# A change to a kernel

A Trainium2 kernel in Tile for eight cores. Each change is traced through the code before it is run; then its result is given, and at the end why.

## The inputs

From the reference program:

~~~python
D_MODEL = 2048
BATCH = 1
SEQ = 256
DEPTH = 2
CHUNK = 64
Q_BLOCK = 128
N_A = DEPTH // 2
N_B = DEPTH - N_A
PLE_DIM = 256
RMS_EPS = 1e-6
NEG_INF = -1e30
SB_HEAD_DIM = 128
SB_HEADS = D_MODEL // SB_HEAD_DIM
SB_WIDTH = SB_HEADS * SB_HEAD_DIM
QK_NOPE_DIM = 128
QK_ROPE_DIM = 64
V_HEAD_DIM = 128
MLA_HEADS = D_MODEL // V_HEAD_DIM
Q_LORA_RANK = D_MODEL // 4
KV_LORA_RANK = D_MODEL // 4
MLA_WIDTH = MLA_HEADS * V_HEAD_DIM
QK_HEAD_DIM = QK_NOPE_DIM + QK_ROPE_DIM
ROPE_THETA = 10000.0
DEPTH_2 = 1
MIX_WIDTH = D_MODEL
ATTN_WIDTH = MIX_WIDTH // 2
CONV_WIDTH = MIX_WIDTH - ATTN_WIDTH
N_HEADS = 8
HEAD_DIM = ATTN_WIDTH // N_HEADS
QK_DIM = HEAD_DIM // 2
CONV_K = 3
D_FF = ((8 * D_MODEL + 3 * 256 - 1) // (3 * 256)) * 256
N_BUCKETS = 32
MAX_DISTANCE = 128
NORM_EPS = 1e-6
SUBLN_EPS = 1e-5
IN_COLS = 3 * ATTN_WIDTH + 3 * CONV_WIDTH
_drawn_inputs = setup_float32
def setup_float32(seed=0):
    out = dict(first_inputs(seed))
    for name, value in second_inputs(seed + 1).items():
        if name != "x":
            out[name + "_2"] = value
    return out
def setup_float32(seed=0):
    import zlib
    import numpy as np
    out = dict(_drawn_inputs(seed))
    spreads = {}
    factors = {'lambda_q2_2': 8.0,
     'lambda_k2_2': 8.0,
     'subln_gain_2': 31.068,
     'conv_norm_gain_2': 22.538,
     'norm_ffn_post_2': 2.675,
     'lambda_q1_2': 64.0,
     'lambda_k1_2': 8.0}
    for name, (base, spread) in spreads.items():
        noise = np.random.default_rng([zlib.crc32(name.encode()), seed]).standard_normal(out[name].shape)
        drawn = base * np.exp(spread * noise) if base else spread * noise
        out[name] = __import__('jax').numpy.asarray(drawn.astype(out[name].dtype))
    for name, factor in factors.items():
        out[name] = (out[name] * factor).astype(out[name].dtype)
    return out
def setup_inputs():
    return {k: jnp.asarray(v).astype(jnp.bfloat16) for k, v in setup_float32(0).items()}
~~~

## The kernel

This version passes the check below. Parts that the changes do not touch are left out, as marked.

~~~python
import math
import ml_dtypes
import numpy as np
import concourse.bass as bass
from concourse import mybir
BF = mybir.dt.bfloat16
F32 = mybir.dt.float32
ALU = mybir.AluOpType
ACT = mybir.ActivationFunctionType
AX = mybir.AxisListType
ALL8 = ("core_a", "core_b", "hbm")
GROUPS = [list(range(8))]
NEG = -1e30
D = 2048
T = 256
EPS = 1e-6
# ... lines 17 to 41 left out
def const_tables():
    bf = ml_dtypes.bfloat16
    i = np.arange(128)
    ident = np.eye(128)
# ... lines 46 to 49 left out
    dup64 = (i[:, None] % 64 == i[None, :] % 64).astype(np.float64)
    same32 = (i[:, None] % 32 == i[None, :] % 32) / 2048.0
    cb = np.concatenate([neg_u, mask_a, mask_b, anti, dup64, same32], axis=1).astype(bf)
# ... lines 53 to 58 left out
    cf = np.concatenate([np.concatenate([cos] * 4, axis=0), np.concatenate([-sin, sin, -sin, sin], axis=0)], axis=1)
# ... lines 60 to 62 left out
    pt = np.zeros((8, 128, 2), np.float32)
# ... lines 64 to 74 left out
class Exchange:
# ... lines 76 to 79 left out
    def send(self, dst, src, **how):
        sem = self.cc.sems[self.n]
        self.n += 1
        inc = self.cc.remote_dma_broadcast_einops(dst, src, remote_sem=sem, **how)
        self.cc.wait_inc(sem, inc, acquire=[dst])
# ... lines 85 to 90 left out
HALF = "R p f -> S p R f"
ROW = "R p f -> S (R p) f"
def body(tc, nc, ins, outs, es):
    G, SY = nc.gpsimd, nc.sync
    V, S, PE = [InOrder(tc, e) for e in (nc.vector, nc.scalar, nc.tensor)]
    def load(out, in_, **how):
        tc.keep_in_program_order(SY.dma_start(out=out, in_=in_, **how))
    cst = es.enter_context(tc.sbuf_pool(name="cst", bufs=1))
    wp = es.enter_context(tc.sbuf_pool(name="wp", bufs=9))
    agp = es.enter_context(tc.sbuf_pool(name="agp", bufs=5))
    act = es.enter_context(tc.sbuf_pool(name="act", bufs=1))
    tmp = es.enter_context(tc.sbuf_pool(name="tmp", bufs=2))
    psp = es.enter_context(tc.psum_pool(name="psp", bufs=7))
    psw = es.enter_context(tc.psum_pool(name="psw", bufs=1))
    def ps(shape=(128, 256), dt=F32):
        return psp.tile(list(shape), dt, tag="ps", name="ps")
    def t1k(dt=F32, tag="t1k", bufs=8):
        return tmp.tile([128, 256], dt, tag=tag, name=tag, bufs=bufs)
    def b1k(tag, bufs=3):
        return t1k(BF, tag, bufs)
# ... lines 111 to 114 left out
    cf_d = nc.inline_tensor(cf_np, name="cf_tab")
    sel_d = nc.inline_tensor(sel_np, name="sel_tab")
    pt_d = nc.inline_tensor(pt_np, name="pt_tab")
    def vec(ap):
        return ap.rearrange("(c p) -> c p", p=128)
    def wview(ap):
        return ap.rearrange("(c p) n -> p c n", p=128)
    xr = wp.tile([128, 2, D], BF, tag="w", name="xr")
# ... lines 123 to 145 stand in the diff
            load(out=t[:, i * step:(i + 1) * step, :], in_=view[:, i * step:(i + 1) * step, :])
# ... lines 147 to 153 stand in the diff
    load(out=cb[:, 0:2], in_=cbv[:, 0:2])
    neg_u, mask_a, mask_b, anti, dup64, same32b = [cb[:, i, :] for i in range(6)]
# ... lines 156 to 161 stand in the diff
        nonlocal nrow
        eng.dma_start(out=gr[nrow:nrow + n, :], in_=ap)
        off[name] = nrow
        nrow += n
    rows("post0", vec(ins["norm_post"][0]), 2)
    rows("post1", vec(ins["norm_post"][1]), 2)
    rows("pre1", vec(ins["norm_pre"][1]), 16)
    rows("kvn", vec(ins["kv_norm"][:]), 16)
    rows("ffnpost", vec(ins["norm_ffn_post_2"][0]), 16)
    rows("mixpre", vec(ins["norm_mix_pre_2"][0]), 16)
    rows("mixpost", vec(ins["norm_mix_post_2"][0]), 2)
    rows("ffnpre", vec(ins["norm_ffn_pre_2"][0]), 16)
    rows("ffnown", vec(ins["norm_ffn_pre_2"][0])[bass.ds(pid * 2, 2), :], 2, SY)
# ... lines 175 to 181 stand in the diff
    load(out=ptt[:], in_=pt_d[bass.ds(pid, 1), :, :].rearrange("o p k -> (o p) k"))
    sel = cst.tile([8, 256], BF, name="sel")
    G.dma_start(out=sel[:], in_=sel_d[:, :])
    selq, selkv = sel[:, 0:128], sel[:, 128:256]
    lamr = act.tile([128, 4, 64], BF, name="lamr")
    for i, nm in enumerate(("lambda_q1_2", "lambda_k1_2", "lambda_q2_2", "lambda_k2_2")):
        G.dma_start(out=lamr[:, i, :], in_=ins[nm][0].partition_broadcast(128))
    oh = act.tile([32, 384], BF, name="oh")
    G.dma_start(out=oh[:], in_=oh_d[:, :])
    rb = act.tile([32, 1], BF, name="rb")
    G.dma_start(out=rb[:], in_=ins["rel_bias_2"][:, :])
    xo = act.tile([128, 2, 256], BF, name="xo")
    load(out=xo[:], in_=ins["x"][0].rearrange("(b p) n -> p b n", p=128)[:, :, bass.ds(pid * 256, 256)])
    pr = act.tile([128, 2, 2, 256], BF, name="pr")
    load(out=pr[:], in_=ins["p"][:, 0].rearrange("d (b p) n -> p d b n", p=128))
    wpp = act.tile([128, 2, 2, 256], BF, name="wpp")
# ... lines 198 to 203 stand in the diff
        V.memset(cs[:, i:i + 1], val)
    ones = cst.tile([128, 128], BF, name="ones")
    V.memset(ones[:], 1.0)
    neg_1 = cst.tile([128, 128], BF, name="neg_1")
    V.memset(neg_1[:], -1.0)
    ones128 = cst.tile([128, 128], BF, name="ones128")
    V.memset(ones128[:], 1.0 / 128)
    sel2048 = cst.tile([8, 128], BF, name="sel2048")
    V.memset(sel2048[:], 1.0 / 2048)
    sel1024 = cst.tile([8, 128], BF, name="sel1024")
    V.memset(sel1024[:], 1.0 / 1024)
    identf = cst.tile([128, 128], F32, name="identf")
    V.tensor_copy(identf[:], ident)
    def rsqrt(dst, src, scale=1.0, eps=0, ln_scale=None, power=-0.5):
        t = tmp.tile(list(src.shape), F32, tag="ln%d" % src.shape[-1], name="ln", bufs=3)
        S.activation(t[:], src, ACT.Ln, bias=cs[0:src.shape[0], eps:eps + 1], scale=scale)
# ... lines 220 to 225 stand in the diff
        S.activation(t[0:n, :], src, ACT.Exp, scale=-1.0)
        S.activation(t[0:n, :], t[0:n, :], ACT.Ln, bias=1.0)
        S.activation(dst, t[0:n, :], ACT.Exp, scale=-1.0)
    scr = cst.tile([128, 16], BF, name="scr")
    ngate = 0
    def gate(ap):
        nonlocal ngate
# ... lines 233 to 265 stand in the diff
        for i in range(n):
            PE.matmul(p, lhsT=lhsTs[i], rhs=rhss[i], start=start and i == 0, stop=stop and i == n - 1)
    def cols(w, m, n=128):
# ... lines 269 to 280 stand in the diff
    V.tensor_copy(r_a[:], prb[:])
    rq_a = act.tile([128, 256], F32, name="rq_a", tag="rx", bufs=2)
    V.tensor_scalar(rq_a[:], prb[:], 128.0 ** -0.5, None, ALU.mult)
    mm(pqs[1][:], cols(wq, 1), xgs)
    kT = act.tile([128, 2, 256], BF, name="kT", tag="bk")
    qT = act.tile([128, 2, 256], BF, name="qT", tag="bq")
    for h in range(2):
        V.tensor_tensor(kT[:, h], pks[h][:], r_a[:], ALU.mult)
# ... lines 289 to 291 left out
    for h in range(2):
        z = ps((128, 384))
        PE.matmul(z[:, 0:256], lhsT=kT[:, h, 0:128], rhs=qT[:, h, :], start=True, stop=False, skip_group_check=True)
        PE.matmul(z[:, 0:128], lhsT=ident, rhs=mask_a, start=False, stop=True, skip_group_check=True)
        PE.matmul(z[:, 256:384], lhsT=kT[:, h, 128:256], rhs=qT[:, h, 128:256], start=False, stop=False, skip_group_check=True)
        PE.matmul(z[:, 256:384], lhsT=ident, rhs=mask_a, start=False, stop=True, skip_group_check=True)
        na = tmp.tile([128, 384], F32, tag="na", name="na")
# ... lines 299 to 308 left out
    sgs = [t1k(), t1k()]
    V.tensor_tensor(gss[0][:], pgs_[0][:], r_a[:], ALU.mult)
    for h in range(2):
# ... lines 312 to 315 left out
        wT = tmp.tile([128, 384], BF, tag="wT", name="wT")
        S.activation(wT[:], z[:], ACT.Exp)
        wts.append(wT)
    sigmoid(sgs[0][:], gss[0][:])
    mm(pgs_[1][:], cols(wg, 1), xgs)
    V.tensor_tensor(gss[1][:], pgs_[1][:], r_a[:], ALU.mult)
    V.tensor_tensor(sgs[0][:], gss[0][:], sgs[0][:], ALU.mult)
    sigmoid(sgs[1][:], gss[1][:])
    V.tensor_tensor(sgs[1][:], gss[1][:], sgs[1][:], ALU.mult)
    vA = act.tile([128, 2, 256], BF, name="vA", tag="bv")
    for b in range(2):
        p = ps()
# ... lines 328 to 337 stand in the diff
        PE.matmul(p[:, 0:256], lhsT=v[:, 0, h0:h0 + n], rhs=w[:, 0:256], start=True, stop=False, skip_group_check=True)
        PE.matmul(p[:, 128:256], lhsT=v[:, 1, h0:h0 + n], rhs=w[:, 256:384], start=False, stop=True, skip_group_check=True)
    def ag_tile(name):
        return agp.tile([128, 2, 8, 256], BF, tag="ag", name=name)
    def st_tile(name):
        return act.tile([8, 256], BF, name=name, tag="st", bufs=2)
    oAll = ag_tile("oAll")
    ex = Exchange(tc, [oAll[:]], 2)
    oA = act.tile([128, 2, 256], BF, name="oA", tag="bo")
    for h in range(2):
        po = ps()
        pv_out(po, vA, wts[h], h * 128)
        V.tensor_tensor(oA[:, h, :], po[:], sgs[h][:], ALU.mult)
# ... lines 351 to 376 stand in the diff
        return [allt[:, j, rr, :] for rr in range(8)]
    def wcols(w, j, m, n=128):
        return [w[:, 2 * rr + j, m * 128:m * 128 + n] for rr in range(8)]
    pxo = ps((128, 2, 256), BF)
    for m in range(2):
        for b in range(2):
# ... lines 383 to 396 stand in the diff
            S.copy(hp[:, m], p[:])
        return hp
    def pre_gate(y, wpg, rhss, m):
# ... lines 400 to 408 stand in the diff
            PE.matmul(p[:], lhsT=ones[:, 0:1], rhs=sq, start=i == 0, stop=i == len(sqs) - 1)
        return p
    def row_stat(sqs, name):
        p = row_mm(sqs)
        row = act.tile([1, 256], BF, name=name, tag="row", bufs=2)
        S.copy(row[:], p[:])
        return row
    def sum_bc(st, sel_):
        p = ps()
        PE.matmul(p[:], lhsT=sel_, rhs=st[:], start=True, stop=True)
        return p
    def rbc_of(st, sel_, name, ln_scale=None):
        p = sum_bc(st, sel_)
        r = act.tile([128, 256], F32, name=name, tag="rr", bufs=4)
        t = rsqrt(r[:], p[:], ln_scale=ln_scale)
        return r, t
    def rtok_of(st, sel_, name):
        p = ps((128, 2))
        for b in range(2):
            PE.matmul(p[:, b:b + 1], lhsT=st[:, b * 128:(b + 1) * 128], rhs=sel_[:, 0:1], start=True, stop=True)
        r = act.tile([128, 2], F32, name=name)
        rsqrt(r[:], p[:])
        return r
    def out_proj(oall, wo, post, tagname, fill):
        goAll = ag_tile(tagname + "go")
        st = st_tile(tagname + "st1")
        ex = Exchange(tc, [goAll[:], st[:]], 3)
        p = [ps(), ps()]
        for m in range(2):
            mm(p[m][:], wcols(wo, 0, m), chunks(oall, 0), stop=False)
        go = act.tile([128, 2, 256], BF, name="go", tag="go")
        sqs = []
        for m in range(2):
            mm(p[m][:], wcols(wo, 1, m), chunks(oall, 1), start=False)
            sq = b1k("sq")
            V.tensor_scalar(go[:, m, :], p[m][:], gain(post, 1, m), None, ALU.mult)
            ex.send(goAll[:, m], go[:, m], repeat=HALF)
            S.activation(sq[:], p[m][:], ACT.Square)
            sqs.append(sq[:])
        row = row_stat(sqs, tagname + "row1")
        ex.send(st[:], row[:], repeat=ROW)
        ex.close()
        fill()
        return go, goAll, st
    def gate_stage(go, goAll, st, wpg, ypre, hp, x_in, tagname, fill):
        xAll = ag_tile(tagname + "xAll")
        st2 = st_tile(tagname + "st2")
        ex = Exchange(tc, [xAll[:], st2[:]], 3)
# ... lines 457 to 489 stand in the diff
            ex.send(xAll[:, m], xb[:, m], repeat=HALF)
        for m in range(2):
            sq = b1k("sq")
            S.activation(sq[:], xb[:, m], ACT.Square)
            sqs.append(sq[:])
        row = row_stat(sqs, tagname + "row2")
        ex.send(st2[:], row[:], repeat=ROW)
        ex.close()
# ... lines 498 to 549 stand in the diff
    pc = ps()
# ... lines 551 to 661 stand in the diff
        PE.transpose(p[:, 0:128], w[:, 256:384], ident)
        PE.transpose(p[:, 128:256], w[:, 0:128], ident)
        PE.transpose(p[:, 256:384], w[:, 128:256], ident)
        wT = tmp.tile([128, 384], BF, tag="wT", name="wT")
        V.tensor_copy(wT[:], p[:])
        return wT
    scs = []
    for h in range(2):
        s = ps((128, 384))
        scs.append(s)
        hs = slice(h * 64, h * 64 + 64)
        PE.matmul(s[:, 0:256], lhsT=qn[:, h, 128:256], rhs=kn[:, h, :], start=True, stop=False, skip_group_check=True)
        PE.matmul(s[:, 0:256], lhsT=qr[hs, 128:256], rhs=kr[hs, :], start=False, stop=False, skip_group_check=True)
        PE.matmul(s[:, 128:256], lhsT=ident, rhs=mask_b, start=False, stop=True, skip_group_check=True)
# ... lines 676 to 682 stand in the diff
        V.reciprocal(sm[:], sm[:])
# ... lines 684 to 691 stand in the diff
    for h in range(2):
        wT = transpose_w(pbs[h])
        po = ps()
        pv_out(po, vB, wT, h * 128)
# ... lines 696 to 731 stand in the diff
    def xj(w, k):
        return [[w[:, 2 * rr + j, k * 128:(k + 1) * 128] for rr in range(8)] for j in range(2)]
    def proj2(k):
        p = ps()
        for j in range(2):
            mm(p[:], xj(w2[k // 2], k % 2)[j], chunks(x4All, j), start=j == 0, stop=j == 1)
        return p
    pq2, pk2 = ps(), ps()
    for j in range(2):
        mm(pq2[:], xj(w2[0], 0)[j], chunks(x4All, j), start=j == 0, stop=j == 1)
        mm(pk2[:], xj(w2[0], 1)[j], chunks(x4All, j), start=j == 0, stop=j == 1)
    psum4 = sum_bc(st4, sel2048[:])
    r4 = act.tile([128, 256], F32, name="r4", tag="rr", bufs=4)
    ln4 = rsqrt(r4[:], psum4[:])
    r4s = act.tile([128, 256], F32, name="r4s", tag="rx", bufs=2)
    S.activation(r4s[:], ln4[:], ACT.Exp, scale=-0.5, bias=cs[:, 4:5])
    r4q = act.tile([128, 256], F32, name="r4q")
    S.activation(r4q[:], ln4[:], ACT.Exp, scale=-1.0)
    scale2(3)
# ... lines 751 to 758 left out
    scs = []
# ... lines 760 to 778 left out
    for lo, hi, j in ((256, 384, 1), (0, 256, 0)):
# ... lines 780 to 797 left out
    ex = Exchange(tc, [acAll[:], st5[:]], 3)
# ... lines 799 to 826 left out
    ex = Exchange(tc, [mAll[:], st6[:]], 3)
# ... lines 828 to 833 left out
    rc, _ = rbc_of(st5, sel1024[:], "rc")
    mb = act.tile([128, 2, 256], BF, name="mb", tag="mb")
    mix = act.tile([128, 2, 256], F32, name="mix")
    sqs = []
# ... lines 838 to 847 left out
    for m in range(2):
        V.tensor_tensor(mix[:, m], pc2[m][:], rc[:], ALU.mult)
        V.tensor_tensor(mix[:, m], pa[m][:], mix[:, m], ALU.add)
        sq = b1k("sq")
# ... lines 852 to 860 left out
    load(out=wgf[2][:, :, 192:256], in_=vuf[:, :, 640:704])
# ... lines 862 to 874 left out
    r6, _ = rbc_of(st6, sel2048[:], "r6")
# ... lines 876 to 880 left out
    for lo, n in ((0, 1), (1, 1), (2, 2), (4, 4)):
# ... lines 882 to 888 left out
    ex = Exchange(tc, [st7[:], x5t[:]], 2)
    x5 = act.tile([128, 2, 256], F32, name="x5", tag="res", bufs=2)
    sqs = []
    for m in range(2):
        V.scalar_tensor_tensor(x5[:, m, :], mix[:, m, :], gain("mixpost", 1, m), r6[:], ALU.mult, ALU.mult)
        V.tensor_tensor(x5[:, m], x5[:, m], x4[:, m], ALU.add)
        sq = b1k("sq")
# ... lines 896 to 899 left out
    def unit(w, lo, n=128):
# ... lines 901 to 923 left out
    r5, _ = rbc_of(st7, sel2048[:], "r5")
# ... lines 925 to 930 left out
    gh5 = t1k()
    V.tensor_tensor(gh5[0:64, :], ptl[0:64, :], r5[0:64, :], ALU.mult)
    u5 = t1k()
    S.copy(u5[0:64, :], ptl[64:128, :])
    V.tensor_tensor(u5[0:64, :], u5[0:64, :], r5[0:64, :], ALU.mult)
    V.tensor_tensor(u5[0:64, :], u5[0:64, :], gh5[0:64, :], ALU.mult)
    th5 = t1k()
    sigmoid(th5[0:64, :], gh5[0:64, :])
    V.tensor_tensor(fT[0:64, 5, :], th5[0:64, :], u5[0:64, :], ALU.mult)
    pg4, pu4 = unit(wgf[2], 0), unit(wuf[2], 0)
    glu(4, pg4[:], pu4[:])
    x5p = act.tile([128, 2, 2, 4, 32], F32, name="x5p", tag="wuk")
# ... lines 943 to 949 stand in the diff
    S.copy(x5T[:], px[:])
    snd = agp.tile([128, 4, 8, 4, 32], BF, tag="ag", name="snd")
    rcv = agp.tile([128, 4, 8, 4, 32], BF, tag="ag", name="rcv")
    ex = Exchange(tc, [rcv[:]], 4)
    for q in range(4):
# ... lines 955 to 960 left out
        for i in range(2):
            dst = snd[:, q, :, 2 * i:2 * i + 2, :].rearrange("p s m t -> p m s t")
            src = pds[i][:].rearrange("p m (s t) -> p m s t", s=8)
            if i == 0:
                V.tensor_copy(dst, src)
            else:
                S.copy(dst, src)
        ex.send(rcv[:, q], snd[:, q], rearrange="R p S m t -> S p R m t")
# ... lines 969 to 971 left out
        for rr in range(8):
# ... lines 973 to 994 left out
    ex = Exchange(tc, [fin[:]], 2)
# ... lines 996 to 1003 left out
~~~

## The check

Each version is built for the chip and then run in the instruction-level simulator with its race detector on. The run must end, and the outputs must be finite and agree with the reference within bounds. A version can fail by a data race, a semaphore race, a deadlock, NaN or inf, wrong values, a read of memory that it has not written, or a refusal by the build. The simulator fills memory that was never written with NaN and refuses most reads of bytes that still belong to an earlier tile. Tile gives a tile its slot at its first write; tiles of one tag take their slots in the order in which the code first writes them, while other ready work may be reordered; a deadlock over slots is found when the kernel is built. The race detector takes semaphore waits and drains, with what follows from them, as order. Queue order serves between TensorE's matmuls and transposes, except in the row-tile case below; on another engine it does not order a compute instruction's write after an earlier compute instruction's read, whatever the distance. It also counts as data races, when nothing orders them, two engines on one PSUM bank and 32-partition quadrant, reads included; two matmuls from different row tiles of one tiling mode into one bank and quadrant; and two Pool instructions in which different Q7 cores both read or both write the same 16 partitions, the cores being counted from each operand's start partition. A wait on an engine's compute instruction covers its earlier compute instructions. Most reads of SBUF or PSUM bytes last written under another tensor's name are refused, padding included.

## Change 1, to the kernel above

~~~diff
--- before.py
+++ after.py
@@ -123,23 +123,22 @@
     xv = ins["x"][0].rearrange("(b p) n -> p b n", p=128)
     def load_x(eng, i):
         eng.dma_start(out=xr[:, :, i * 512:(i + 1) * 512], in_=xv[:, :, i * 512:(i + 1) * 512])
+    S.preload_act_table_set("natural_log_exp_and_others")
     idt = cst.tile([128, 128], BF, name="idt")
+    gra = cst.tile([16, 128], BF, name="gra")
+    load_x(SY, 0)
     S.dma_start(out=idt[:], in_=id_d[:, :])
-    load_x(SY, 0)
-    load_x(S, 1)
-    load_x(SY, 2)
-    gra = cst.tile([16, 128], BF, name="gra")
     S.dma_start(out=gra[:], in_=vec(ins["norm_pre"][0]))
-    load_x(S, 3)
+    for i in range(1, 4):
+        load_x(S, i)
     ident = idt[:]
-    S.preload_act_table_set("natural_log_exp_and_others")
     pid = SY.partition_id()
     pid4 = SY.snap(pid % 4)
     low = SY.snap(1 - pid // 4)
     high = SY.snap(pid // 4)
     def wtile(name):
         return wp.tile([128, 16, 256], BF, tag="w", name=name)
-    def load_cols(name, view, n=4):
+    def load_cols(name, view, n=8):
         t = wtile(name)
         step = 16 // n
         for i in range(n):
@@ -147,7 +146,7 @@
         return t
     wia = wview(ins["w_in_a"][0])
     def load_a(name, o):
-        return load_cols(name, wia[:, :, bass.ds(pid * 256 + o * D, 256)])
+        return load_cols(name, wia[:, :, bass.ds(pid * 256 + o * D, 256)], 4)
     wk, wq = load_a("wk", 1), load_a("wq", 0)
     cb = cst.tile([128, 6, 128], BF, name="cb")
     cbv = cb_d[:, :].rearrange("p (k n) -> p k n", n=128)
@@ -156,6 +155,8 @@
     wg, wv = load_a("wg", 3), load_a("wv", 2)
     off = {}
     nrow = 0
+    wz = cst.tile([128, 256], BF, name="wz")
+    V.memset(wz[:], 0.0)
     gr = cst.tile([128, 128], BF, name="gr")
     V.memset(gr[:], 0.0)
     def rows(name, ap, n, eng=G):
@@ -175,7 +176,6 @@
     rows("convw", ins["conv_w_2"][0], 3)
     rows("convg", vec(ins["conv_norm_gain_2"][0]), 1)
     rows("subln", vec(ins["subln_gain_2"][0]), 1)
-    load(out=cb[:, 2:6], in_=cbv[:, 2:6])
     rows("qln", vec(ins["q_latent_norm"][0])[bass.ds(pid4, 1), :], 1, SY)
     rows("kvln", vec(ins["kv_latent_norm"][:])[bass.ds(pid4, 1), :], 1, SY)
     ptt = cst.tile([128, 2], F32, name="ptt")
@@ -198,6 +198,12 @@
     load(out=wpp[:], in_=ins["w_ple_proj"][:, :, :].rearrange("d (c p) n -> p d c n", p=128))
     wpg0 = load_cols("wpg0", wview(ins["w_ple_gate"][0]))
     woa = load_cols("woa", wview(ins["w_out_a"][0]))
+    wc = wp.tile([128, 16, 128], BF, tag="w", name="wc")
+    wcv = (wview(ins["w_in_b"][0]), wview(ins["w_dkv"][:, :]))
+    for src, cond in zip(wcv, (low, high)):
+        for i in range(8):
+            load(out=wc[:, 2 * i:2 * i + 2], in_=src[:, 2 * i:2 * i + 2, bass.ds(pid4 * 128, 128)], cond=cond)
+    load(out=cb[:, 2:6], in_=cbv[:, 2:6])
     LNQ_A, LNQ_B, LNQ_2 = -0.5 * math.log(128.0), -0.5 * math.log(192.0), -0.5 * math.log(64.0)
     cs = cst.tile([128, 8], F32, name="cs")
     for i, val in enumerate((EPS, 1e-5, LNQ_A, LNQ_B, LNQ_2)):
@@ -220,6 +226,11 @@
         bias = 0.0 if ln_scale is None else cs[0:src.shape[0], ln_scale:ln_scale + 1]
         S.activation(dst, t[:], ACT.Exp, scale=power, bias=bias)
         return t
+    def rsqrt0(dst, src):
+        t = tmp.tile(list(src.shape), F32, tag="ln%d" % src.shape[-1], name="ln", bufs=3)
+        S.activation(t[:], src, ACT.Ln)
+        S.activation(dst, t[:], ACT.Exp, scale=-0.5)
+        return t
     def sigmoid(dst, src):
         t = t1k(F32, "sgm", 3)
         n = src.shape[0]
@@ -233,33 +244,50 @@
         load(out=scr[0:1, ngate:ngate + 1], in_=ap)
         ngate += 1
     wrm = psw.tile([128, 512], F32, name="wrm")
-    def warm(n):
+    def warm(n, src=None):
+        src = xr[:, 0, 0:256] if src is None else src
         for _ in range(n):
-            PE.matmul(wrm[:, 0:256], lhsT=ident, rhs=cb[:, 0:2, :], start=True, stop=True)
+            PE.matmul(wrm[:, 0:256], lhsT=src[:, 0:128], rhs=src, start=True, stop=True)
     xT = agp.tile([128, 16, 256], BF, tag="ag", name="xT")
     xg = agp.tile([128, 16, 256], BF, tag="ag", name="xg")
+    ssq8 = act.tile([128, 2, 4], F32, name="ssq8")
     ssq = act.tile([128, 2], F32, name="ssq")
-    junk = agp.tile([128, 2, D], BF, tag="ag", name="junk")
+    junk = agp.tile([128, 2, 512], BF, tag="ag", name="junk")
     gpre0 = cst.tile([128, 16], F32, name="gpre0")
-    pts = []
-    for q in range(4):
+    warm(14, wz[:])
+    def transpose_x(q):
         pt = ps((128, 4, 256), BF)
         for c in range(4):
             for b in range(2):
                 PE.transpose(pt[:, c, b * 128:(b + 1) * 128], xr[:, b, (4 * q + c) * 128:(4 * q + c + 1) * 128], ident)
-        if q == 0:
-            pga = ps((128, 16), BF)
-            PE.transpose(pga[:], gra[:], ident[0:16, 0:16])
-            V.tensor_copy(gpre0[:], pga[:])
+        return pt
+    def take_x(q, pt):
         V.tensor_tensor(xg[:, 4 * q:4 * q + 4, :], pt[:], gpre0[:, 4 * q:4 * q + 4].unsqueeze(2).to_broadcast([128, 4, 256]), ALU.mult)
-        pts.append(pt)
-        if q < 2:
-            S.copy(xT[:, 4 * q:4 * q + 4, :], pt[:])
-    S.activation(junk[:, 0, :], xr[:, 0, :], ACT.Square, accum_out=ssq[:, 0:1])
-    V.scalar_tensor_tensor(junk[:, 1, :], xr[:, 1, :], 1.0, xr[:, 1, :], ALU.mult, ALU.mult, accum_out=ssq[:, 1:2])
-    for q in range(2, 4):
-        S.copy(xT[:, 4 * q:4 * q + 4, :], pts[q][:])
+        xq = xr[:, :, q * 512:(q + 1) * 512]
+        V.scalar_tensor_tensor(junk[:, 1, :], xq[:, 1, :], 1.0, xq[:, 1, :], ALU.mult, ALU.mult, accum_out=ssq8[:, 1, q:q + 1])
+        S.activation(junk[:, 0, :], xq[:, 0, :], ACT.Square, accum_out=ssq8[:, 0, q:q + 1])
+        S.copy(xT[:, 4 * q:4 * q + 4, :], pt[:])
+    def k_part(q):
+        for h in range(2):
+            for c in range(4 * q, 4 * q + 4):
+                PE.matmul(pks[h][:], lhsT=wk[:, c, h * 128:(h + 1) * 128], rhs=xg[:, c, :], start=c == 0, stop=c == 15)
+    pt0 = transpose_x(0)
+    PE.matmul(wrm[:, 256:272], lhsT=gra[:], rhs=ident[0:16, 0:16], start=True, stop=True)
+    V.tensor_copy(gpre0[:], wrm[:, 256:272])
+    take_x(0, pt0)
+    pt1 = transpose_x(1)
+    take_x(1, pt1)
+    pks = [ps(), ps()]
+    k_part(0)
+    pt2 = transpose_x(2)
+    take_x(2, pt2)
+    k_part(1)
+    pt3 = transpose_x(3)
+    take_x(3, pt3)
+    k_part(2)
+    k_part(3)
     rt_a = act.tile([128, 2], F32, name="rt_a")
+    V.tensor_reduce(ssq[:], ssq8[:], AX.X, ALU.add)
     rsqrt(rt_a[:], ssq[:], 1.0 / D)
     def mm(p, lhsTs, rhss, start=True, stop=True):
         n = len(lhsTs)
@@ -269,12 +297,9 @@
         return [w[:, c, m * 128:m * 128 + n] for c in range(16)]
     xgs = [xg[:, c, :] for c in range(16)]
     xTs = [xT[:, c, :] for c in range(16)]
-    pks = [ps(), ps()]
+    prb = ps()
     pqs = [ps(), ps()]
-    for h in range(2):
-        mm(pks[h][:], cols(wk, h), xgs)
     mm(pqs[0][:], cols(wq, 0), xgs)
-    prb = ps()
     for b in range(2):
         PE.matmul(prb[:, b * 128:(b + 1) * 128], lhsT=rt_a[:, b:b + 1].to_broadcast([128, 128]), rhs=identf[:], start=True, stop=True)
     r_a = act.tile([128, 256], F32, name="r_a", tag="rx", bufs=2)
@@ -328,10 +353,9 @@
         mm(p[:], [xg[:, c, b * 128:(b + 1) * 128] for c in range(16)], [wv[:, c, :] for c in range(16)])
         S.activation(vA[:, b, :], p[:], ACT.Identity, scale=rt_a[:, b:b + 1])
         if b == 0:
-            pg = ps((128, 128), BF)
-            PE.transpose(pg[:], gr[:], ident)
+            PE.matmul(wrm[:, 256:384], lhsT=gr[:], rhs=ident, start=True, stop=True)
             gn = cst.tile([128, 128], F32, name="gn")
-            V.tensor_copy(gn[:], pg[:])
+            V.tensor_copy(gn[:], wrm[:, 256:384])
     def gain(name, n=1, i=0):
         return gn[:, off[name] + i:off[name] + i + n]
     def pv_out(p, v, w, h0, n=128):
@@ -351,26 +375,28 @@
         ex.send(oAll[:, h], oA[:, h], repeat=HALF)
     ex.close()
     gb = cst.tile([128, 6, 16], BF, name="gb")
-    tg = tmp.tile([128, 16], F32, tag="tg", name="tg")
-    V.tensor_scalar(tg[:], gain("pre1", 16), ptt[:, 0:1], None, ALU.mult)
-    V.scalar_tensor_tensor(gb[:, 0], gain("kvn", 16), ptt[:, 1:2], tg[:], ALU.mult, ALU.add)
-    for i, nm in enumerate(("kvn", "pre1", "mixpre", "ffnpre")):
-        V.tensor_copy(gb[:, 1 + i], gain(nm, 16))
     gC = cst.tile([128, 1], F32, name="gC")
-    V.tensor_scalar(gC[:], gain("qln"), ptt[:, 0:1], None, ALU.mult)
-    V.scalar_tensor_tensor(gC[:], gain("kvln"), ptt[:, 1:2], gC[:], ALU.mult, ALU.add)
     gmix = cst.tile([128, 2], F32, name="gmix")
-    V.tensor_tensor(gmix[:], gain("mixpost", 2), gain("ffnown", 2), ALU.mult)
     gsub = cst.tile([128, 1], F32, name="gsub")
-    V.tensor_scalar(gsub[:], gain("subln"), 0.8, None, ALU.mult)
-    lam = act.tile([128, 2], F32, name="lam")
-    lp = tmp.tile([128, 2, 64], F32, tag="lp", name="lp", bufs=1)
-    V.tensor_tensor(lp[:], lamr[:, 0:4:2, :], lamr[:, 1:4:2, :], ALU.mult)
-    V.tensor_reduce(lam[:], lp[:], AX.X, ALU.add)
-    S.activation(lam[:], lam[:], ACT.Exp)
     nlam = act.tile([128, 1], F32, name="nlam")
-    V.tensor_tensor(nlam[:], lam[:, 1:2], lam[:, 0:1], ALU.subtract)
-    V.tensor_scalar(nlam[:], nlam[:], -0.2, None, ALU.add)
+    def gain_constants():
+        tg = tmp.tile([128, 16], F32, tag="tg", name="tg")
+        V.tensor_scalar(tg[:], gain("pre1", 16), ptt[:, 0:1], None, ALU.mult)
+        V.scalar_tensor_tensor(gb[:, 0], gain("kvn", 16), ptt[:, 1:2], tg[:], ALU.mult, ALU.add)
+        for i, nm in enumerate(("kvn", "pre1", "mixpre", "ffnpre")):
+            V.tensor_copy(gb[:, 1 + i], gain(nm, 16))
+        V.tensor_scalar(gC[:], gain("qln"), ptt[:, 0:1], None, ALU.mult)
+        V.scalar_tensor_tensor(gC[:], gain("kvln"), ptt[:, 1:2], gC[:], ALU.mult, ALU.add)
+        V.tensor_tensor(gmix[:], gain("mixpost", 2), gain("ffnown", 2), ALU.mult)
+        V.tensor_scalar(gsub[:], gain("subln"), 0.8, None, ALU.mult)
+    def lambda_constant():
+        lam = act.tile([128, 2], F32, name="lam")
+        lp = tmp.tile([128, 2, 64], F32, tag="lp", name="lp", bufs=1)
+        V.tensor_tensor(lp[:], lamr[:, 0:4:2, :], lamr[:, 1:4:2, :], ALU.mult)
+        V.tensor_reduce(lam[:], lp[:], AX.X, ALU.add)
+        S.activation(lam[:], lam[:], ACT.Exp)
+        V.tensor_tensor(nlam[:], lam[:, 1:2], lam[:, 0:1], ALU.subtract)
+        V.tensor_scalar(nlam[:], nlam[:], -0.2, None, ALU.add)
     def scale_w(w, i, n):
         V.tensor_tensor(w, w, gb[:, i].unsqueeze(2).to_broadcast([128, 16, n]), ALU.mult)
     def chunks(allt, j):
@@ -383,14 +409,16 @@
             PE.transpose(pxo[:, m, b * 128:(b + 1) * 128], xo[:, b, m * 128:(m + 1) * 128], ident)
     x_own = act.tile([128, 2, 256], F32, name="x_own", tag="res", bufs=2)
     S.copy(x_own[:], pxo[:])
-    def ple_proj(d):
+    def ple_transpose(d):
         pT = act.tile([128, 2, 256], BF, name=f"pT{d}", tag="pT")
         pp = ps((128, 2, 256), BF)
         for c in range(2):
             for b in range(2):
                 PE.transpose(pp[:, c, b * 128:(b + 1) * 128], pr[:, d, b, c * 128:(c + 1) * 128], ident)
         S.copy(pT[:], pp[:])
-        hp = act.tile([128, 2, 256], F32, name=f"hpp{d}", tag="hpp")
+        return pT
+    def ple_proj(d, pT):
+        hp = act.tile([128, 2, 256], F32, name=f"hpp{d}", tag="hpp", bufs=2)
         for m in range(2):
             p = ps()
             mm(p[:], [wpp[:, d, c, m * 128:(m + 1) * 128] for c in range(2)], [pT[:, c, :] for c in range(2)])
@@ -400,9 +428,12 @@
         p = ps()
         mm(p[:], cols(wpg, m), rhss)
         S.copy(y[:, m], p[:])
-    hpp = ple_proj(0)
+    pT0 = ple_transpose(0)
     ypre = act.tile([128, 2, 256], F32, name="ypre0", tag="ypre")
     pre_gate(ypre, wpg0, xTs, 0)
+    hpp = ple_proj(0, pT0)
+    gain_constants()
+    scale_w(wc[:], 0, 128)
     def row_mm(sqs):
         p = ps((1, 256))
         for i, sq in enumerate(sqs):
@@ -457,33 +488,24 @@
         py = [ps(), ps()]
         for m in range(2):
             mm(py[m][:], wcols(wpg, 0, m), chunks(goAll, 0), stop=False)
+        mm(py[0][:], wcols(wpg, 1, 0), chunks(goAll, 1), start=False)
         psum = sum_bc(st, sel2048[:])
+        mm(py[1][:], wcols(wpg, 1, 1), chunks(goAll, 1), start=False)
         r = act.tile([128, 256], F32, name=tagname + "r1", tag="rr", bufs=4)
-        lnr = rsqrt(r[:], psum[:])
-        rinv = t1k()
-        S.activation(rinv[:], lnr[:], ACT.Exp, scale=0.5)
-        yb = act.tile([128, 2, 256], BF, name="yb", tag="yb")
-        x1 = [t1k(F32, "x1", 2) for _ in range(2)]
-        V.tensor_tensor(x1[0][:], go[:, 0], r[:], ALU.mult)
-        for m in range(2):
-            V.tensor_tensor(yb[:, m], ypre[:, m], rinv[:], ALU.mult)
-        V.tensor_tensor(x1[1][:], go[:, 1], r[:], ALU.mult)
-        for m in range(2):
-            V.tensor_tensor(x1[m][:], x1[m][:], x_in[:, m], ALU.add)
-        mm(py[0][:], wcols(wpg, 1, 0), chunks(goAll, 1), start=False, stop=False)
-        mm(py[1][:], wcols(wpg, 1, 1)[0:4], chunks(goAll, 1)[0:4], start=False, stop=False)
-        PE.matmul(py[0][:], lhsT=ident, rhs=yb[:, 0], start=False, stop=True)
-        mm(py[1][:], wcols(wpg, 1, 1)[4:8], chunks(goAll, 1)[4:8], start=False, stop=False)
-        PE.matmul(py[1][:], lhsT=ident, rhs=yb[:, 1], start=False, stop=True)
-        fill(0)
+        rsqrt(r[:], psum[:])
         xb = act.tile([128, 2, 256], BF, name=tagname + "xb", tag="xb")
         xn = act.tile([128, 2, 256], F32, name=tagname + "xn", tag="res", bufs=2)
-        t, sig, u, sqs = [], [], [], []
+        t, sig, x1, sqs = [], [], [], []
         for m in range(2):
             t.append(t1k())
+            x1.append(t1k(F32, "x1", 2))
             V.tensor_tensor(t[m][:], py[m][:], r[:], ALU.mult)
+            V.tensor_tensor(t[m][:], t[m][:], ypre[:, m], ALU.add)
             sig.append(t1k())
             sigmoid(sig[m][:], t[m][:])
+            V.tensor_tensor(x1[m][:], go[:, m], r[:], ALU.mult)
+            V.tensor_tensor(x1[m][:], x1[m][:], x_in[:, m], ALU.add)
+        fill(0)
         for m in range(2):
             V.tensor_tensor(t[m][:], sig[m][:], hp[:, m], ALU.mult)
             V.tensor_tensor(xb[:, m], t[m][:], x1[m][:], ALU.add)
@@ -498,52 +520,56 @@
         for m in range(2):
             V.tensor_tensor(xn[:, m], t[m][:], x1[m][:], ALU.add)
         fill(1)
-        return xn, xAll, st2
-    gate(oAll[0:1, 1, 0, 0:1])
-    wuk = act.tile([128, 4, 256], BF, name="wuk", tag="wuk")
-    load(out=wuk[:], in_=wview(ins["w_uk"][:, :]))
-    wuv = act.tile([128, 4, 256], BF, name="wuv", tag="wuv")
-    load(out=wuv[:], in_=wview(ins["w_uv"][:, :]))
-    cf = cst.tile([128, 512], F32, name="cf")
-    load(out=cf[:], in_=cf_d[:, :])
-    cos_t, sin_t = cf[:, 0:256], cf[:, 256:512]
-    def fill_a():
-        pre_gate(ypre, wpg0, xTs, 1)
-        warm(6)
-    go, goAll, st = out_proj(oAll, woa, "post0", "a", fill_a)
-    gate(goAll[0:1, 1, 0, 0:1])
-    wc = wp.tile([128, 16, 128], BF, tag="w", name="wc")
-    for i in range(2):
-        load(out=wc[:, 8 * i:8 * i + 8], in_=wview(ins["w_in_b"][0])[:, 8 * i:8 * i + 8, bass.ds(pid4 * 128, 128)], cond=low)
-        load(out=wc[:, 8 * i:8 * i + 8], in_=wview(ins["w_dkv"][:, :])[:, 8 * i:8 * i + 8, bass.ds(pid4 * 128, 128)], cond=high)
-    wgb = load_cols("wgb", wview(ins["w_in_b"][0])[:, :, bass.ds(512 + pid * 256, 256)])
+        return xn, xAll, st2, xb
     bm = act.tile([128, 256], BF, name="bm")
+    rv = act.tile([1, 384], BF, name="rv")
+    rv_d = nc.dram_tensor("rv_scratch", [1, 384], BF)
     def rel_bias():
         pb = ps((1, 384))
         PE.matmul(pb[:], lhsT=rb[:], rhs=oh[:], start=True, stop=True)
-        rv = act.tile([1, 384], BF, name="rv")
         S.copy(rv[:], pb[:])
         V.memset(rv[:, 256:384], NEG)
-        rv_d = nc.dram_tensor("rv_scratch", [1, 384], BF)
-        G.dma_start(out=rv_d[:, :], in_=rv[:])
+        S.dma_start(out=rv_d[:, :], in_=rv[:])
+    def rel_bias_back():
         row = rv_d[:, :]
-        G.dma_start(out=bm[:], in_=bass.AP(row.tensor, row.offset, [[1, 128], [1, 256]]))
+        S.dma_start(out=bm[:], in_=bass.AP(row.tensor, row.offset, [[1, 128], [1, 256]]))
+    def fill_a():
+        pre_gate(ypre, wpg0, xTs, 1)
+    go, goAll, st = out_proj(oAll, woa, "post0", "a", fill_a)
+    gate(go[0:1, 1, 0:1])
+    wgb = load_cols("wgb", wview(ins["w_in_b"][0])[:, :, bass.ds(512 + pid * 256, 256)])
+    wuq = act.tile([128, 4, 2, 192], BF, name="wuq", tag="wuq")
+    for i in range(4):
+        load(out=wuq[:, i], in_=ins["w_uq"][0][i * 128:(i + 1) * 128, :].rearrange("p (h n) -> p h n", h=2))
+    cf = cst.tile([128, 512], F32, name="cf")
+    cos_t, sin_t = cf[:, 0:256], cf[:, 256:512]
+    wqr = act.tile([128, 4, 2, 128], BF, name="wqr")
     hps = [hpp, None]
     def fill_ga(part):
         if part == 0:
-            warm(20)
+            pT1 = ple_transpose(1)
+            lambda_constant()
+            hps[1] = ple_proj(1, pT1)
+            rel_bias()
         else:
-            scale_w(wc[:], 0, 128)
-            hps[1] = ple_proj(1)
-            warm(12)
+            rel_bias_back()
             scale_w(wgb[:], 2, 256)
-    x2, x2All, st2 = gate_stage(go, goAll, st, wpg0, ypre, hpp, x_own, "a", fill_ga)
+            warm(8)
+            for h in range(2):
+                V.tensor_copy(wqr[:, :, 0, h * 64:h * 64 + 64], wuq[:, :, h, 128:192])
+                for i in range(2):
+                    V.tensor_copy(wqr[:, :, 1, h * 64 + i * 32:h * 64 + i * 32 + 32], wuq[:, :, h, 128 + (i ^ 1) * 32:160 + (i ^ 1) * 32])
+    x2, x2All, st2, xb2 = gate_stage(go, goAll, st, wpg0, ypre, hpp, x_own, "a", fill_ga)
     hpp1 = hps[1]
-    gate(x2All[0:1, 1, 0, 0:1])
+    gate(xb2[0:1, 1, 0:1])
     wkr = wp.tile([128, 16, 128], BF, tag="w", name="wkr")
-    load(out=wkr[:, :, 0:64], in_=wview(ins["w_dkv"][:, :])[:, :, 512:576])
-    wuq = act.tile([128, 4, 2, 192], BF, name="wuq", tag="wuq")
-    load(out=wuq[:], in_=ins["w_uq"][0].rearrange("(c p) (h n) -> p c h n", p=128, h=2))
+    for i in range(4):
+        load(out=wkr[:, 4 * i:4 * i + 4, 0:64], in_=wview(ins["w_dkv"][:, :])[:, 4 * i:4 * i + 4, 512:576])
+    wuk = act.tile([128, 4, 256], BF, name="wuk", tag="wuk")
+    wuv = act.tile([128, 4, 256], BF, name="wuv", tag="wuv")
+    load(out=cf[:], in_=cf_d[:, :])
+    load(out=wuk[:], in_=wview(ins["w_uk"][:, :]))
+    load(out=wuv[:], in_=wview(ins["w_uv"][:, :]))
     cAll = agp.tile([128, 8, 256], BF, tag="ag", name="cAll")
     st3 = st_tile("st3")
     ex = Exchange(tc, [cAll[:], st3[:]], 2)
@@ -551,111 +577,103 @@
     for j in range(2):
         mm(pc[:], [wc[:, 2 * rr + j, :] for rr in range(8)], chunks(x2All, j), start=j == 0, stop=j == 1)
     x2s = [x2All[:, c % 2, c // 2, :] for c in range(16)]
-    pg0 = ps()
-    mm(pg0[:], cols(wgb, 0)[0:4], x2s[0:4], stop=False)
+    usq = b1k("sq")
+    S.activation(usq[:], pc[:], ACT.Square)
+    ub = act.tile([128, 256], BF, name="ub")
+    V.tensor_scalar(ub[:], pc[:], gC[:], None, ALU.mult)
+    ex.send(cAll[:], ub[:], repeat=HALF)
     psum2 = sum_bc(st2, sel2048[:])
-    mm(pg0[:], cols(wgb, 0)[4:16], x2s[4:16], start=False)
+    ms = act.tile([1, 256], F32, name="ms")
+    V.tensor_scalar(ms[:], psum2[0:1, :], 128.0 * EPS, 128.0 * EPS * EPS, ALU.mult, ALU.add)
     r2 = act.tile([128, 256], F32, name="r2", tag="rr", bufs=4)
     rsqrt(r2[:], psum2[:])
-    ub = act.tile([128, 256], BF, name="ub")
-    V.scalar_tensor_tensor(ub[:], pc[:], gC[:], r2[:], ALU.mult, ALU.mult)
-    ex.send(cAll[:], ub[:], repeat=HALF)
-    usq = b1k("sq")
-    S.activation(usq[:], pc[:], ACT.Square)
-    r2s = act.tile([1, 256], F32, name="r2s")
-    V.tensor_tensor(r2s[:], r2[0:1, :], r2[0:1, :], ALU.mult)
+    psq = row_mm([usq[:]])
     row3 = act.tile([1, 256], BF, name="row3", tag="row", bufs=2)
-    V.tensor_tensor(row3[:], row_mm([usq[:]])[:], r2s[:], ALU.mult)
+    V.tensor_tensor(row3[:], psq[:], ms[:], ALU.add)
     ex.send(st3[:], row3[:], repeat=ROW)
     ex.close()
+    gate(ub[0:1, 0:1])
+    wpg1 = load_cols("wpg1", wview(ins["w_ple_gate"][1]))
+    wob = load_cols("wob", wview(ins["w_out_b"][0]))
+    win2 = wview(ins["w_in_2"][0])
+    w2 = [wtile(f"w2_{k}") for k in range(3)]
+    def load2(blocks):
+        for b in blocks:
+            for i in range(8):
+                load(out=w2[b // 2][:, 2 * i:2 * i + 2, (b % 2) * 128:(b % 2) * 128 + 128], in_=win2[:, 2 * i:2 * i + 2, bass.ds(pid * 128 + b * 1024, 128)])
+    def scale2(b, eng=V):
+        w = w2[b // 2][:, :, (b % 2) * 128:(b % 2) * 128 + 128]
+        eng.tensor_tensor(w, w, gb[:, 3].unsqueeze(2).to_broadcast([128, 16, 128]), ALU.mult)
+    load2((0, 1))
+    x2s = [x2All[:, c % 2, c // 2, :] for c in range(16)]
+    pg0 = ps()
+    mm(pg0[:], cols(wgb, 0), x2s)
+    V.tensor_tensor(wkr[:, :, 0:64], wkr[:, :, 0:64], gb[:, 1].unsqueeze(2).to_broadcast([128, 16, 64]), ALU.mult)
+    for i in range(2):
+        V.tensor_copy(wkr[:, :, 64 + i * 32:96 + i * 32], wkr[:, :, (i ^ 1) * 32:(i ^ 1) * 32 + 32])
     csk = act.tile([128, 256], F32, name="csk")
     V.tensor_tensor(csk[0:64, :], cos_t[0:64, :], r2[0:64, :], ALU.mult)
     V.tensor_tensor(csk[64:128, :], sin_t[64:128, :], r2[64:128, :], ALU.mult)
     sgB = act.tile([128, 2, 256], F32, name="sgB")
+    gB = [t1k(), t1k()]
     def silu_b(m, p):
-        g_ = t1k()
-        V.tensor_tensor(g_[:], p[:], r2[:], ALU.mult)
-        sg_ = t1k()
-        sigmoid(sg_[:], g_[:])
-        return g_, sg_
-    sb0 = silu_b(0, pg0)
-    pg1 = ps()
-    mm(pg1[:], cols(wgb, 1), x2s)
-    V.tensor_tensor(wkr[:, :, 0:64], wkr[:, :, 0:64], gb[:, 1].unsqueeze(2).to_broadcast([128, 16, 64]), ALU.mult)
-    for i in range(2):
-        V.tensor_copy(wkr[:, :, 64 + i * 32:96 + i * 32], wkr[:, :, (i ^ 1) * 32:(i ^ 1) * 32 + 32])
-    V.tensor_tensor(sgB[:, 0], sb0[0][:], sb0[1][:], ALU.mult)
-    sb1 = silu_b(1, pg1)
-    wqr = act.tile([128, 4, 2, 128], BF, name="wqr")
+        V.tensor_tensor(gB[m][:], p[:], r2[:], ALU.mult)
+        sigmoid(sgB[:, m], gB[m][:])
+    pkr = ps()
+    mm(pkr[:], [wkr[:, c, :] for c in range(16)], x2s)
+    silu_b(0, pg0)
+    kab = b1k("kab", 1)
+    V.tensor_tensor(kab[:], pkr[:], csk[:], ALU.mult)
+    pq = [ps(), ps()]
+    pk = [ps(), ps()]
+    qn = act.tile([128, 2, 256], BF, name="qn", tag="bq")
     for h in range(2):
-        V.tensor_copy(wqr[:, :, 0, h * 64:h * 64 + 64], wuq[:, :, h, 128:192])
-        for i in range(2):
-            V.tensor_copy(wqr[:, :, 1, h * 64 + i * 32:h * 64 + i * 32 + 32], wuq[:, :, h, 128 + (i ^ 1) * 32:160 + (i ^ 1) * 32])
-    V.tensor_tensor(sgB[:, 1], sb1[0][:], sb1[1][:], ALU.mult)
-    gate(cAll[0:1, 0, 0:1])
-    wob = load_cols("wob", wview(ins["w_out_b"][0]))
-    wpg1 = load_cols("wpg1", wview(ins["w_ple_gate"][1]))
-    win2 = wview(ins["w_in_2"][0])
-    w2 = [wtile(f"w2_{k}") for k in range(3)]
-    def load2(blocks):
-        for b in blocks:
-            for i in range(2):
-                load(out=w2[b // 2][:, 8 * i:8 * i + 8, (b % 2) * 128:(b % 2) * 128 + 128], in_=win2[:, 8 * i:8 * i + 8, bass.ds(pid * 128 + b * 1024, 128)])
-    def scale2(b):
-        scale_w(w2[b // 2][:, :, (b % 2) * 128:(b % 2) * 128 + 128], 3, 128)
-    load2((0, 1))
-    pq = [ps(), ps()]
+        mm(pk[h][:], [wuk[:, c, h * 128:(h + 1) * 128] for c in range(4)], [cAll[:, 4 + c, :] for c in range(4)])
+    prkv = sum_bc(st3, selkv)
+    prt = ps((128, 4))
+    for i, b in enumerate((1, 0)):
+        PE.matmul(prt[:, i:i + 1], lhsT=st3[:, b * 128:(b + 1) * 128], rhs=selq[:, 0:1], start=True, stop=True)
+    for b in range(2):
+        PE.matmul(prt[:, 2 + b:3 + b], lhsT=st3[:, b * 128:(b + 1) * 128], rhs=selkv[:, 0:1], start=True, stop=True)
+    rkv = act.tile([128, 256], F32, name="rkv", tag="rr", bufs=4)
+    rsqrt0(rkv[:], prkv[:])
+    rtk = act.tile([128, 4], F32, name="rtk")
+    lnt = rsqrt0(rtk[:], prt[:])
+    rq_t = act.tile([128, 2], F32, name="rq_t")
+    S.activation(rq_t[:], lnt[:, 0:2], ACT.Exp, scale=-0.5, bias=cs[:, 3:4])
     for h in range(2):
         mm(pq[h][:], [wuq[:, c, h, 0:128] for c in range(4)], [cAll[:, c, :] for c in range(4)])
-    prq, prkv = sum_bc(st3, selq), sum_bc(st3, selkv)
-    rq = act.tile([128, 256], F32, name="rq", tag="rr", bufs=4)
-    rsqrt(rq[:], prq[:], ln_scale=3)
-    rkv = act.tile([128, 256], F32, name="rkv", tag="rr", bufs=4)
-    rsqrt(rkv[:], prkv[:])
-    rkv_t = rtok_of(st3, selkv, "rkv_t")
-    qn = act.tile([128, 2, 256], BF, name="qn", tag="bq")
-    for h in range(2):
-        V.tensor_tensor(qn[:, h], pq[h][:], rq[:], ALU.mult)
-    pk = [ps(), ps()]
-    kn = act.tile([128, 2, 256], BF, name="kn", tag="bk")
-    for h in range(2):
-        mm(pk[h][:], [wuk[:, c, h * 128:(h + 1) * 128] for c in range(4)], [cAll[:, 4 + c, :] for c in range(4)])
-        V.tensor_tensor(kn[:, h], pk[h][:], rkv[:], ALU.mult)
-    qa, qb = t1k(), t1k()
-    V.tensor_tensor(qa[:], cos_t, rq[:], ALU.mult)
-    V.tensor_tensor(qb[:], sin_t, rq[:], ALU.mult)
+        S.copy(qn[:, h], pq[h][:])
     pqr = [ps(), ps()]
     for k in range(2):
         mm(pqr[k][:], [wqr[:, c, k, :] for c in range(4)], [cAll[:, c, :] for c in range(4)])
-    V.tensor_tensor(qa[:], pqr[0][:], qa[:], ALU.mult)
-    V.tensor_tensor(qb[:], pqr[1][:], qb[:], ALU.mult)
+    kn = act.tile([128, 2, 256], BF, name="kn", tag="bk")
+    for h in range(2):
+        V.tensor_tensor(kn[:, h], pk[h][:], rkv[:], ALU.mult)
+    qa, qb = t1k(), t1k()
+    V.tensor_tensor(qa[:], pqr[0][:], cos_t, ALU.mult)
+    V.tensor_tensor(qb[:], pqr[1][:], sin_t, ALU.mult)
     qr = act.tile([128, 256], BF, name="qr")
     V.tensor_tensor(qr[:], qa[:], qb[:], ALU.add)
-    pkr = ps()
-    mm(pkr[:], [wkr[:, c, :] for c in range(16)], x2s)
-    kab = b1k("kab", 1)
-    V.tensor_tensor(kab[:], pkr[:], csk[:], ALU.mult)
+    pkd = ps()
+    PE.matmul(pkd[:], lhsT=dup64, rhs=kab[:], start=True, stop=True)
+    kr = act.tile([128, 256], BF, name="kr")
+    S.copy(kr[:], pkd[:])
     pvs = []
     for b in range(2):
         p = ps()
         mm(p[:], [cAll[:, 4 + c, b * 128:(b + 1) * 128] for c in range(4)], [wuv[:, c, :] for c in range(4)])
         pvs.append(p)
-        if b == 0:
-            pkd = ps()
-            PE.matmul(pkd[:], lhsT=dup64, rhs=kab[:], start=True, stop=True)
-    kr = act.tile([128, 256], BF, name="kr")
-    S.copy(kr[:], pkd[:])
-    vB = act.tile([128, 2, 256], BF, name="vB", tag="bv")
-    for b in range(2):
-        S.activation(vB[:, b, :], pvs[b][:], ACT.Identity, scale=rkv_t[:, b:b + 1])
-    def softmax_rows(s):
+    def softmax_rows(s, scale=None):
         mx = tmp.tile([128, 2], F32, tag="mx", name="mx", bufs=4)
         V.reduce_max(mx[:, 0:1], s[:, 0:256], AX.X, negate=True)
         V.reduce_max(mx[:, 1:2], s[:, 256:384], AX.X, negate=True)
+        if scale is not None:
+            V.tensor_tensor(mx[:], mx[:], scale, ALU.mult)
         e = tmp.tile([128, 384], F32, tag="na", name="e")
         sm = tmp.tile([128, 2], F32, tag="sm", name="sm", bufs=4)
-        S.activation(e[:, 0:256], s[:, 0:256], ACT.Exp, bias=mx[:, 0:1], accum_out=sm[:, 0:1])
-        S.activation(e[:, 256:384], s[:, 256:384], ACT.Exp, bias=mx[:, 1:2], accum_out=sm[:, 1:2])
+        for i, (lo, hi) in enumerate(((0, 256), (256, 384))):
+            S.activation(e[:, lo:hi], s[:, lo:hi], ACT.Exp, bias=mx[:, i:i + 1], scale=1.0 if scale is None else scale[:, i:i + 1], accum_out=sm[:, i:i + 1])
         return e, sm
     def transpose_w(w):
         p = ps((128, 384), BF)
@@ -676,7 +694,12 @@
         PE.matmul(s[:, 256:384], lhsT=qn[:, h, 0:128], rhs=kn[:, h, 0:128], start=True, stop=False, skip_group_check=True)
         PE.matmul(s[:, 256:384], lhsT=qr[hs, 0:128], rhs=kr[hs, 0:128], start=False, stop=False, skip_group_check=True)
         PE.matmul(s[:, 256:384], lhsT=ident, rhs=mask_b, start=False, stop=True, skip_group_check=True)
-    ess = [softmax_rows(s) for s in scs]
+    vB = act.tile([128, 2, 256], BF, name="vB", tag="bv")
+    for b in range(2):
+        S.activation(vB[:, b, :], pvs[b][:], ACT.Identity, scale=rtk[:, 2 + b:3 + b])
+    ess = [softmax_rows(s, rq_t[:]) for s in scs]
+    pg1 = ps()
+    mm(pg1[:], cols(wgb, 1), x2s)
     pbs = []
     for e, sm in ess:
         pb_ = tmp.tile([128, 384], BF, tag="pb", name="pb")
@@ -684,8 +707,10 @@
         V.tensor_scalar(pb_[:, 0:256], e[:, 0:256], sm[:, 0:1], None, ALU.mult)
         V.tensor_scalar(pb_[:, 256:384], e[:, 256:384], sm[:, 1:2], None, ALU.mult)
         pbs.append(pb_)
+    silu_b(1, pg1)
+    for m in range(2):
+        V.tensor_tensor(sgB[:, m], gB[m][:], sgB[:, m], ALU.mult)
     ypre1 = act.tile([128, 2, 256], F32, name="ypre1", tag="ypre")
-    pre_gate(ypre1, wpg1, x2s, 0)
     oBall = ag_tile("oBall")
     ex = Exchange(tc, [oBall[:]], 2)
     oB = act.tile([128, 2, 256], BF, name="oB", tag="bo")
@@ -696,36 +721,34 @@
         V.tensor_tensor(oB[:, h, :], po[:], sgB[:, h], ALU.mult)
         ex.send(oBall[:, h], oB[:, h], repeat=HALF)
     ex.close()
-    warm(12)
-    gate(oBall[0:1, 1, 0, 0:1])
+    gate(oB[0:1, 1, 0:1])
     load2((2,))
     scale2(0)
     scale2(1)
+    pre_gate(ypre1, wpg1, x2s, 0)
     def fill_b():
         pre_gate(ypre1, wpg1, x2s, 1)
-        rel_bias()
-        warm(6)
         scale2(2)
     go, goAll, st = out_proj(oBall, wob, "post1", "b", fill_b)
-    gate(goAll[0:1, 1, 0, 0:1])
+    gate(go[0:1, 1, 0:1])
     load2((4, 5))
     def fill_gb(part):
         if part == 0:
-            warm(20)
+            warm(8)
         else:
-            warm(20)
+            warm(12)
             scale2(4)
             scale2(5)
-    x4, x4All, st4 = gate_stage(go, goAll, st, wpg1, ypre1, hpp1, x2, "b", fill_gb)
-    gate(x4All[0:1, 1, 0, 0:1])
+    x4, x4All, st4, xb4 = gate_stage(go, goAll, st, wpg1, ypre1, hpp1, x2, "b", fill_gb)
+    gate(xb4[0:1, 1, 0:1])
     load2((3,))
     wo2 = load_cols("wo2", wview(ins["w_out_2"][0]))
     wgf, wuf = [None] * 3, [None] * 3
     vgf, vuf = wview(ins["w_gate_2"][0]), wview(ins["w_up_2"][0])
     def ffn_w(dst, nm, g, v, n=256):
         t = wtile(f"{nm}{g}")
-        for i in range(4):
-            load(out=t[:, 4 * i:4 * i + 4, 0:n], in_=v[:, 4 * i:4 * i + 4, g * 256:g * 256 + n])
+        for i in range(8):
+            load(out=t[:, 2 * i:2 * i + 2, 0:n], in_=v[:, 2 * i:2 * i + 2, g * 256:g * 256 + n])
         dst[g] = t
     ffn_w(wgf, "wgf", 0, vgf)
     ffn_w(wuf, "wuf", 0, vuf)
@@ -943,7 +966,7 @@
     for e in range(2):
         for j in range(2):
             S.copy(x5p[:, e, j], x5t[:].rearrange("p (c e) j t -> p e j c t", e=2)[:, e, j])
-    x5T = act.tile([128, 512], F32, name="x5T", tag="hpp")
+    x5T = act.tile([128, 512], F32, name="x5T", tag="hpp", bufs=2)
     px = ps((128, 512))
     for g in range(4):
         PE.transpose(px[:, g * 128:(g + 1) * 128], x5p[:, g // 2, g % 2].rearrange("p c t -> p (c t)"), identf[:])
~~~

### Trace

1. The diff, hunk by hunk.
- Setup: DMA reorder (`xr`, `idt`, `gra`); `load_cols` takes 8 pieces, `load_a` 4.
- `wz`: new [128,256] bf16, memset 0.
- `cb[:,2:6]` is loaded later; `wc` (tag `w`) is loaded earlier, all `low` pieces before all `high` ones.
- `rsqrt0`: no epsilon.
- `warm` reads `xr` or `wz`; `wrm` columns 256:272 and 256:384 take the two gain transposes as matmuls.
- x phase: `ssq8`, smaller `junk`, `k_part` interleaved with transposes.
- Gains and lambda become functions; `ple_proj` is split; `hpp` gets bufs=2.
- `gate_stage`: the `yb` fold into PSUM is replaced by an add of `ypre`.
- `gate` reads local tiles; rel-bias DMAs go from G to S.
- MLA stage: `ub` is sent unscaled, `row3` gets an epsilon term, q is scaled inside the softmax.
- Later: `wpg1`/`wob` swap, finer loads, fewer warms, `x5T` bufs=2.

2. x loads and weights. `load_x(SY,0)` plus `load_x(S,1..3)` cover 4 x 512 = 2048 columns. `load_cols` with n=8: step 2, slices 0:2, 6:8, 14:16, so 16 chunks. `wc`: i=0 writes 0:2, i=7 writes 14:16. `low = 1 - pid // 4` and `high = pid // 4`, so exactly one source lands on each core. Closed.

3. Warm start. `warm(14, wz[:])` uses lhsT [128,128], rhs [128,256], output `wrm[:,0:256]`. `V.memset(wz[:], 0.0)` writes it under that name earlier. Closed.

4. `wrm` as transpose target. `lhsT=gra[:]` [16,128], `rhs=ident[0:16,0:16]` gives [128,16] in fp32, which `V.tensor_copy(gpre0[:], ...)` reads. Could a later warm write to this bank collide with the Vector read? Both name tile `wrm`, and Tile serializes same-bank accesses of two engines within one tensor. `start=True` clears bits and not data (the Trainium skill, PSUM), so columns 256 and up survive. `gr` at 256:384 is alike, after its full memset.

5. PSUM slots, first half. Seven `ps` slots, first writes: pt0, pt1, pks0, pks1, pt2, pt3, pqs0; `prb` is eighth and takes pt0's slot, freed once `take_x(0)` has run. `take_x(0)` needs only `gpre0` from `wrm`. `k_part(0)` writes c=0..3 with start at c=0, `k_part(3)` ends with stop at c=15; each half has its own bank, so no other group clears its bits. Closed.

6. `ssq8` is fp32, entries [h,q] for q=0..3 written by S for h=0 and V for h=1; `tensor_reduce` over X gives [128,2]. The four 512-column sums make the row sum used with 1/D. Closed.

7. Names. `gain_constants()` is called after `gn`, `gb` and `scale_w` exist, and before `scale_w(wc[:], 0, 128)` reads `gb[:,0]`. `lambda_constant` runs in `fill_ga(0)`. `pT` has one slot: pT0's reads end in `ple_proj(0, pT0)` before pT1. `hpp1` is written while `hpp` is still needed by `sig * hp`; two bufs hold both, and `x5T` agrees on bufs=2 and 2 KiB.

8. Gate algebra. Formerly (py + ypre/r)*r; now `t = py*r`, then `+ ypre`. Equal. `py[1]` now stops in its second `mm`; each accumulator has its own bank. Closed.

9. Slots of tag `w`. First writes: xr, wk, wq, wg, wv, wpg0, woa, wc, wgb fill nine. `warm(8)` in `fill_ga(1)` and `warm(12)` in `fill_gb(1)` read `xr` late, so its slot stays held. Does `wkr`, the tenth, wait for it? `wkr` is read before the `fill_gb` warms on PE, so a strict rotation would close a cycle. But slots come from the free pool: `wk` is released after the k matmuls, so `wkr` takes that slot. Then wpg1, wob, w2_0, w2_1, w2_2 take wq, wg, wv, woa, wpg0, all finished by their consumers earlier in order. With `xr` held eight slots remain; live at most around w2_2: wgb, wkr, wpg1, wob and three `w2`, seven. Any further `warm` in omitted lines cannot be judged. Closed on the printed lines.

10. Gates. `gate(go[0:1, 1, 0:1])`, `xb2`, `ub[0:1, 0:1]`, `oB` are [1,1] bf16 tiles written earlier by V. Six replace seven, so `scr` columns do not grow. The awaited tiles depend on loads already issued before the gate (`woa`, `wc`, `cb`). No cycle.

11. Rel-bias. `S.dma_start(out=rv_d...)`, later `out=bm` from `rv_d` with offsets 0..127+255=382, below 384. Nothing on one DMA queue orders the pair by itself; the dependency is on the same DRAM tensor, which Tile tracks whatever the issuing engine. `rv` is written by S.copy, then V.memset, then read. Closed.

12. Latent scale. Formerly row = psq*r2², with epsilon in `rsqrt`. Now row = psq + 128·EPS·(s+EPS). Four cores over 512 give mean + EPS(s+EPS), which is the old quantity divided by r2². With `ub` lacking r2 the factor cancels, so `rsqrt0` needs no epsilon and its Ln argument is positive.

13. Query scale. `prt` columns 0,1 take b=1,0; `softmax_rows` column 0 is s[:,0:256], built from `qn[:, h, 128:256]`, hence b=1. They match. `cs[:, 3:4]` is LNQ_B. `qn` and `qr` both lack rq, `kr` keeps r2 in `csk`. The mask is scaled by a positive number and stays hugely negative; `mx` is scaled too, so the exponent is at most about 0. `rtk[:, 2+b]` serves `vB`. Other callers get scale 1.0.

14. PSUM in that stage. pk0, pk1, prkv, prt, pq0, pq1, pqr0 make seven; pqr1 needs `prkv`, which S reads without waiting on later PE work. pv0, pv1, scs0, scs1, pg1 later make five; `vB` needs only `rtk`. `psum2` is read by V (`ms`) and S (Ln), one tile, serialized. Each Vector instruction has one PSUM operand. No cycle.

15. `wkr` columns 64:128 come from scaled 0:64 before `pkr`; `wqr` is filled from `wuq` in `fill_ga(1)`, loaded before. `cf` is loaded before `csk`. The `wpg1`/`wob` order and piecewise loads cover all indices.

16. Forecast. No printed line yields a fault. The riskiest access is the late read of `xr` by `warm`, closed by allocation from the free pool and the early release of `wk`; what remains is the hidden tail's slot use. The version should pass.

Verdict before the run: it passes the check (chance of passing: 71 in 100).

### Result

The version passed the check.

## Why change 1 passed

A near version deadlocked:

~~~text
concourse.bass_interp.DeadlockException: Deadlock detected!
Tile fT_1807 (needed by I-1808, InstMemset from kernel.py::903) is waiting for a slot of tag 'wuq' of pool 'act' (bufs=1); all of that tag's slots are held by wuq_686.
Tile hpp1_775 (needed by I-779, InstTensorCopy from kernel.py::73) is waiting for a slot of tag 'hpp' of pool 'act' (bufs=1); all of that tag's slots are held by hpp0_579.
If the tiles on a line above must be live at the same time, raise bufs= for their tag or give some of them another tag.
Core 0, ins I-783, InstTensorCopy from kernel.py::73 deadlocked waiting for instruction I-779, InstTensorCopy from kernel.py::73 to start in instruction I-783
[cut]
~~~

From that version to this one:

~~~diff
--- before.py
+++ after.py
@@ -419,5 +419,5 @@
         return pT
     def ple_proj(d, pT):
-        hp = act.tile([128, 2, 256], F32, name=f"hpp{d}", tag="hpp")
+        hp = act.tile([128, 2, 256], F32, name=f"hpp{d}", tag="hpp", bufs=2)
         for m in range(2):
             p = ps()
@@ -967,5 +967,5 @@
         for j in range(2):
             S.copy(x5p[:, e, j], x5t[:].rearrange("p (c e) j t -> p e j c t", e=2)[:, e, j])
-    x5T = act.tile([128, 512], F32, name="x5T", tag="hpp")
+    x5T = act.tile([128, 512], F32, name="x5T", tag="hpp", bufs=2)
     px = ps((128, 512))
     for g in range(4):
~~~

The likeliest break is moving `hps[1] = ple_proj(1, pT1)` from `fill_ga(1)` to `fill_ga(0)`. `gate_stage` now runs `fill(0)` before `V.tensor_tensor(t[m][:], sig[m][:], hp[:, m], ALU.mult)`, so hpp1 gets its first write while hpp0 still has a reader to come. Previously the call stood after that read, and one slot was enough.

The near version differs only by `bufs=2` on tag `hpp`. Its message names the fault: hpp1_775 waits for a slot of tag 'hpp' (bufs=1), all "held by hpp0_579". The rule, from the message and the Tile pool, is that a tile's first write waits until a slot of its tag is released, and release follows the last access.

A likely closing path, which the message does not name: `S.copy(hp[:, m], p[:])` blocks S, so the later `S.copy(rv[:], pb[:])` cannot run. `V.memset(rv[:, 256:384], NEG)` overwrites part of its output and waits for it. The multiply that frees hpp0 stands behind that memset on V. This assumes that the wrapper `InOrder`, whose body is left out, keeps program order.

The fT_1807 line about tag 'wuq' is likely a consequence. With `bufs=2` hpp1 takes the second slot and the cycle is gone. The near version was stopped before any chip run; the simulator pass settles nothing there.

The trace in hindsight. Step 7 decided it: "hpp1 is written while hpp is still needed" and "two bufs hold both" name the overlap that the near version's message shows. It did not trace the path through `rv`. Step 16 puts the greatest risk on the late `xr` read; the near version's run shows the `hpp` slot as a proven one. Step 9's list of late warms leaves out `warm(8)` in `fill_gb(0)`, but its bound of at most eight live `w` tiles with `xr` around w2_2 fits the nine slots. The result shows that the slots step 9 weighed close no cycle at the build; it does not show which slot each tile took. The divisors behind step 12's 512 sit in the left-out `sel` tables, and step 13's other softmax callers are left out too; the pass agrees with both.

To carry over. When a producer is moved ahead of the last reader of an earlier tile with the same tag, count the tiles of that tag live at once against `bufs`, and trace whether that reader stands behind the blocked write through another engine.
